# A change to a kernel

A Trainium2 kernel in raw Bass. Each change is traced through the code before it is run; then its result is given, and at the end why.

## The inputs

From the reference program:

~~~python
D_MODEL = 1024
BATCH = 1
SEQ = 256
DEPTH = 2
D_A = 512
CONV_WIDTH = 3
H_B = 4
DK_B = 128
DV_B = 128
D_BK = H_B * DK_B
D_BV = H_B * DV_B
HGRN_CHUNK = 16
G_C = 4
GC_CH = 128
D_C = G_C * GC_CH
SGU_CHUNK = 128
D_FF = 2816
N_EXPERTS = 8
TOP_K = 2
D_FF_EXPERT = 2816
N_DENSE = (DEPTH + 1) // 2
N_MOE = DEPTH // 2
N_IN = 3 * D_A + 2 * D_BK + 2 * D_BV + 2 * D_C + 3 * D_MODEL
EPS = 1e-6
LB_FLOOR = 1e-30
kernel_name = "hybrid_conv_hgrn2_gmlp_moe_adaln"
_drawn_inputs = setup_inputs
def setup_inputs(seed: int = 0) -> dict:
    key = jax.random.key(seed)
    ks = jax.random.split(key, 32)
    f32 = jnp.float32
    def nrm(k, shape, scale):
        return jax.random.normal(k, shape, f32) * scale
    return {
        "x": nrm(ks[0], (BATCH, SEQ, D_MODEL), 1.0),
        "c": nrm(ks[1], (BATCH, D_MODEL), 1.0),
        "ada_w": nrm(ks[2], (DEPTH, D_MODEL, 6 * D_MODEL), D_MODEL ** -0.5),
        "ada_b": nrm(ks[3], (DEPTH, 6 * D_MODEL), 0.02),
        "norm_mix_w": 1.0 + nrm(ks[4], (DEPTH, D_MODEL), 0.02),
        "norm_ffn_w": 1.0 + nrm(ks[5], (DEPTH, D_MODEL), 0.02),
        "w_in": nrm(ks[6], (DEPTH, D_MODEL, N_IN), D_MODEL ** -0.5),
        "conv_w": nrm(ks[7], (DEPTH, CONV_WIDTH, D_A), CONV_WIDTH ** -0.5),
        "hgrn_lb_logits": nrm(ks[8], (DEPTH, D_BK), 0.5),
        "hgrn_norm_w": 1.0 + nrm(ks[9], (DEPTH, D_BV), 0.02),
        "sgu_norm_w": 1.0 + nrm(ks[10], (DEPTH, D_C), 0.02),
        "sgu_w": nrm(ks[11], (DEPTH, G_C, SGU_CHUNK, SGU_CHUNK), SGU_CHUNK ** -0.5),
        "sgu_b": 1.0 + nrm(ks[12], (DEPTH, G_C, SGU_CHUNK), 0.1),
        "w_br_a": nrm(ks[13], (DEPTH, D_A, D_MODEL), D_A ** -0.5),
        "w_br_b": nrm(ks[14], (DEPTH, D_BV, D_MODEL), D_BV ** -0.5),
        "w_br_c": nrm(ks[15], (DEPTH, D_C, D_MODEL), D_C ** -0.5),
        "w_o": nrm(ks[16], (DEPTH, D_MODEL, D_MODEL), D_MODEL ** -0.5),
        "ffn_w1": nrm(ks[17], (N_DENSE, D_MODEL, D_FF), D_MODEL ** -0.5),
        "ffn_w3": nrm(ks[18], (N_DENSE, D_MODEL, D_FF), D_MODEL ** -0.5),
        "ffn_w2": nrm(ks[19], (N_DENSE, D_FF, D_MODEL), D_FF ** -0.5),
        "moe_router_w": nrm(ks[20], (N_MOE, D_MODEL, N_EXPERTS), D_MODEL ** -0.5),
        "moe_router_b": nrm(ks[21], (N_MOE, N_EXPERTS), 0.01),
        "moe_w1": nrm(ks[22], (N_MOE, N_EXPERTS, D_MODEL, D_FF_EXPERT), D_MODEL ** -0.5),
        "moe_w3": nrm(ks[23], (N_MOE, N_EXPERTS, D_MODEL, D_FF_EXPERT), D_MODEL ** -0.5),
        "moe_w2": nrm(ks[24], (N_MOE, N_EXPERTS, D_FF_EXPERT, D_MODEL), D_FF_EXPERT ** -0.5),
        "final_norm_w": 1.0 + nrm(ks[25], (D_MODEL,), 0.02),
    }
def setup_inputs(seed=0):
    import zlib
    import numpy as np
    out = dict(_drawn_inputs(seed))
    spreads = {}
    factors = {'hgrn_lb_logits': 3.821,
     'hgrn_norm_w': 14.009,
     'sgu_norm_w': 17.71,
     'moe_router_b': 33.455,
     'final_norm_w': 7.944,
     'norm_ffn_w': 3.29}
    for name, (base, spread) in spreads.items():
        noise = np.random.default_rng([zlib.crc32(name.encode()), seed]).standard_normal(out[name].shape)
        drawn = base * np.exp(spread * noise) if base else spread * noise
        out[name] = __import__('jax').numpy.asarray(drawn.astype(out[name].dtype))
    for name, factor in factors.items():
        out[name] = (out[name] * factor).astype(out[name].dtype)
    return out
~~~

## The kernel

This version passes the check below. Parts that the changes do not touch are left out, as marked.

~~~python
from contextlib import ExitStack
import concourse.bass as bass
from concourse import mybir
P = 128
F32 = mybir.dt.float32
F32R = mybir.dt.float32r
I32 = mybir.dt.int32
U32 = mybir.dt.uint32
U8 = mybir.dt.uint8
ALU = mybir.AluOpType
ACT = mybir.ActivationFunctionType
AX_X = mybir.AxisListType.X
T = 256
TT = T // P
D = 1024
KD = D // P
HB = 4
FF = 2816
NF = FF // P
NE = 8
# ... lines 21 to 24 left out
CAP = 128
JEX = -(-T // CAP) - 1
REX = (2 * T) // (CAP + 1)
MAXI = NE + REX
# ... lines 29 to 40 left out
PIECE = 1024
GROUPS = [list(range(4 * g, min(4 * g + 4, NF))) for g in range(-(-NF // 4))]
WIDE_ROWS = [0, 1]
TAIL, MIXED = 4, 5
HID = 2 * KD * len(WIDE_ROWS) + KD + KD // 2
NPC = HID + NF
MIXED0 = HID - KD // 2
RAW = 11
SPL = 6
# ... lines 50 to 53 left out
DIRECT = [(1, 0, 2), (1, 0, 3), (0, 0, 2)]
PRODUCTS = [piece for piece in START if piece not in DIRECT]
START_GROUPS = HEAD_GROUPS[:3]
START_UNITS = [(0, g, j) for g in START_GROUPS for j in range(2)]
EVENT_UNITS = START_UNITS[:2]
# ... lines 59 to 62 left out
NORM_SUMS = [7, 6, 11]
LAST_ROWS = 3
BANKWISE = NF - LAST_ROWS
DOWN_TAKE = [int(f % 2 == 0 and f < 2 * KD) for f in range(NF)]
# ... lines 67 to 69 left out
FFN_SUM_AT = next(p for p in range(NF // 2) if sum(FFN_TAKE[:p + 1]) >= KD) + 1
G_W1 = [8, 8, 24, 24, 36, 44]
G_END = [16, 16, 32, 32, 40, 44]
TURN_AT = {20: (0, 1), 36: (2, 3), HID: (4,)}
TURNED = [20, 20, 36, 36, HID]
ROUTE_AT = [12, 18, 24, 32]
# ... lines 76 to 81 stand in the diff
    plan = [("c", "D")] + [(("x", j), "A") for j in range(4)] + [(("vec", 0), "A")]
    for l in range(DEPTH):
        for g in HEAD_GROUPS:
            plan += [((l, g, j), "A" if g in ("f", "ab", "ac", "i", "u") else "D") for j in range(2)
                     if (l, g, j) not in EVENT_UNITS]
            if l == 0 and g == START_GROUPS[-1]:
# ... lines 88 to 93 left out
        if l == 0:
            plan += [(("ffn", j), "D") for j in range(NF)] + [(("mod", s), "D") for s in NORM_SUMS]
# ... lines 96 to 115 left out
UNITS = unit_plan()
EVENTS = event_plan()
UNIT_AT = {k: n for n, (k, _) in enumerate(UNITS)}
EVENT_AT = {k: n for n, (k, _) in enumerate(EVENTS)}
def unit_signals():
# ... lines 121 to 123 left out
    first = keys.index(START_UNITS[2])
    for key in keys[:first] + EVENT_UNITS + keys[first:]:
# ... lines 126 to 140 left out
SIGNAL, NSPLIT = unit_signals()
USED0 = NSPLIT
def dense_pieces():
# ... lines 144 to 149 left out
    for h in range(2):
        for piece in START:
            s, half, p = piece
# ... lines 153 to 207 left out
def program(nc, x, c, ada_w, ada_b, norm_mix_w, norm_ffn_w, w_in, conv_w, lb_logits, hgrn_norm_w,
# ... lines 209 to 211 left out
    with ExitStack() as ctx:
        def sb(name, shape, dt=F32):
            return ctx.enter_context(nc.sbuf_tensor(name, shape, dt))
        def sem(name):
            return ctx.enter_context(nc.semaphore(name))
        psU = [ctx.enter_context(nc.psum_tensor(f"psU{i}", [P, 512], F32)) for i in range(4)]
        psA = [ctx.enter_context(nc.psum_tensor(f"psA{i}", [P, 512], F32)) for i in range(4)]
        T_BANKS = [psA[2 * (EVENT_AT["gather0"] % 2) + j] for j in range(2)]
        Y_BANKS = [psA[2 * ((EVENT_AT["gather0"] + 1) % 2) + j] for j in range(2)]
        raw = sb("raw", [P, RAW, PIECE])
        split = sb("split", [P, SPL, 2, PIECE], F32R)
        yS = sb("yS", [P, 2, HB, T], F32R)
        with ExitStack() as dense:
            hS = dense.enter_context(nc.sbuf_tensor("hS", [P, 2, KD, T], F32R))
            merged = dense.enter_context(nc.sbuf_tensor("merged", [P, KD, T], F32))
        hidE = sb("hidE", [P, 2, NF, CAP], F32R)
        sb("spare", [P, 3 * KD * T - 2 * NF * CAP])
        xE = yS[:, :, :, :].rearrange("p a b t -> p a (b t)").rearrange("p a (k s) -> p a k s", k=KD)
        adacc = sb("adacc", [P, D])
        xT = sb("xT", [P, KD, T])
        sig = sb("sig", [P, 4, 512])
# ... lines 233 to 235 left out
        work = sb("work", [P, 10, 1024])
# ... lines 237 to 246 left out
        ident = sb("ident", [P, P])
# ... lines 248 to 250 left out
        vst = sb("vst", [P, 8])
        early = sb("early", [P, 4])
        ost = sb("ost", [P, 3, TT * HB])
        eps = sb("eps", [P, 1])
# ... lines 255 to 288 left out
        oacc = work[:, 4:6, :]
        ye = work[:, 6, :]
        scf = sc[:, :, :, :].rearrange("p a b c -> p (a b c)")
        gwT = scf[:, 0:T]
# ... lines 293 to 299 left out
        fwbc = adacc[:, :]
# ... lines 301 to 303 left out
        yrows = nc.dram_tensor("expert_rows", (YROWS, D), F32, kind="Internal").ap()
# ... lines 305 to 316 left out
        s_whole = [sem(f"whole_piece_{n}_loaded") for n in range(len(START_UNITS))]
# ... lines 318 to 340 left out
        s_a = sem("act_step")
# ... lines 342 to 345 left out
        s_vst = sem("v_stat_ready")
# ... lines 347 to 357 left out
        s_fr = sem("final_reciprocal")
# ... lines 359 to 364 left out
        s_yst = sem("expert_rows_stored")
        s_allst = sem("other_items_rows_stored")
        s_ygl = sem("expert_rows_gathered")
        s_lastg = sem("last_gates_ready")
        s_rt = sem("routing_ready")
        s_fin = sem("final_rows_ready")
        s_raw = [sem(f"piece{i}_loaded") for i in range(RAW)]
        s_mixed = [sem(f"mixed_piece{j}_first_half_loaded") for j in range(KD // 2)]
        s_hi = sem("act_high_parts")
        s_lo = sem("dve_low_parts")
        s_used = sem("pieces_used")
        s_silu = sem("hidden_silu_rows")
        s_hrow = sem("hidden_rows_ready")
        s_turn = sem("hidden_rows_turned")
        s_hhi = sem("hidden_high_ready")
        s_hlo = sem("hidden_low_ready")
        s_gath = sem("next_tokens_turned")
        s_tok = sem("first_tokens_gathered")
        s_xhi = sem("tokens_high_ready")
        s_xlo = sem("tokens_low_ready")
        s_sct = sem("scatter_results")
        s_add = sem("scatter_added")
# ... lines 387 to 392 stand in the diff
            return scale_acc if s % 6 == 4 else norm_acc.get(s, adacc[:, :])
        block = ctx.enter_context(nc.Block())
        stacks = [
            (stackA[ADA_B:ADA_B + 96, :], ada_b.rearrange("l (r p) -> (l r) p", p=P)),
            (stackA[LB_ROW:LB_ROW + 8, :], lb_logits.rearrange("l (r p) -> (l r) p", p=P)),
# ... lines 398 to 411 left out
        def _(sp):
# ... lines 413 to 418 left out
            def released(pos):
                use = PIECES[pos][0]
                if use == "split":
                    sp.wait_ge(s_lo, ordinal[pos] + 1)
# ... lines 423 to 456 left out
            def load_piece(n, k, src):
# ... lines 458 to 460 left out
                else:
                    for which in range(2):
                        half = raw[:, slot, :].rearrange("p (k w n) -> p k w n", k=2, w=2)[:, :, which, :]
                        sp.dma_start(half, src[which]).then_inc(s_raw[slot] if which else s_mixed[n - MIXED0], 16)
# ... lines 465 to 467 left out
            def first_pieces(i, e):
                for n, (k, src) in enumerate(item_sources(e)[:RAW]):
                    lower(src)
                    sp.wait_ge(s_lo, (i - 1) * NPC + (NSPLIT + NPC - RAW + n + 1))
                    load_piece(n, k, src)
            def other_pieces(i, e):
                for n, (k, src) in list(enumerate(item_sources(e)))[RAW:]:
                    lower(src)
                    sp.wait_ge(s_lo, i * NPC + (NSPLIT + n - RAW + 1))
# ... lines 477 to 485 left out
            n_items = sp.value_load(nitem[0:1, 0:1], min_val=NE, max_val=MAXI)
# ... lines 487 to 491 left out
            done = 0
# ... lines 493 to 499 left out
        def _(pool):
            step = 0
            def link(ins):
                nonlocal step
                step += 1
                ins.then_inc(s_pool, 1)
                pool.wait_ge(s_pool, step)
# ... lines 507 to 523 left out
            for j in range(1, NLEV - 1):
# ... lines 525 to 527 left out
                for back in range(2):
                    part = levels[back][:, j * P:(j + 1) * P].rearrange("p (n c h) -> p n c h", c=2, h=h)[:, :, 1 - back, :]
# ... lines 530 to 551 left out
            n_items = pool.value_load(nitem[0:1, 0:1], min_val=NE, max_val=MAXI)
# ... lines 553 to 568 left out
        def _(pe):
            units, events, pieces = [0], [0], [0]
            def open_unit(key):
                n = units[0]
                assert UNITS[n][0] == key, (key, UNITS[n])
                if n >= 4:
                    who = UNITS[n - 4][1]
                    pe.wait_ge(s_uA if who == "A" else s_uD, emptied(UNITS, n - 4, who))
                units[0] += 1
                return psU[n % 4]
# ... lines 579 to 589 left out
            def mm(o, a, b, start, stop):
                return pe.matmul(o, a, b, start=start, stop=stop, skip_group_check=True)
# ... lines 592 to 602 left out
            def project(key, chunk=None):
                for j in range(2):
                    bank = open_unit(key(j))
                    for q in range(2):
# ... lines 607 to 615 left out
                        last.then_inc(s_used, 1)
                    yield j
            def project_rows(key, back):
# ... lines 619 to 621 left out
                for q in range(4):
                    w = next_split()
                    for tt in range(TT):
                        for kk in range(2):
                            for wp, hp in ((0, 0), (1, 0), (0, 1)):
                                tokens = hS[:, hp, 2 * q + kk, tt * P:(tt + 1) * P]
                                if tt and back:
                                    tokens = h_back[:, hp, 2 * q + kk, :]
# ... lines 630 to 632 left out
                    last.then_inc(s_used, 1)
                    if q % 2:
                        yield q // 2
            def half_rows(banks, nq, x):
                for q in range(nq):
# ... lines 638 to 644 left out
                    last.then_inc(s_used, 1)
# ... lines 646 to 675 left out
            def fill(bank, count):
                for _ in range(count):
                    mm(bank[:, 0:P], ident[:, :], ones[:, :], True, True)
            def direct_piece(n):
                s, h, p = DIRECT[n]
                first = (s, h) not in [piece[:2] for piece in DIRECT[:n]]
                pos = MOD_POS[n]
                bank = psA[2 * (EVENT_AT["half", h] % 2) + 1 - s]
                pe.wait_ge(s_uD, emptied(UNITS, UNIT_AT["c"], "D"))
                pe.wait_ge(s_raw[pos % RAW], 16 * (pos // RAW + 1))
                for kk in range(2):
                    for m in range(4):
                        last = mm(bank[:, m * WIDE:(m + 1) * WIDE], raw[:, pos % RAW, (4 * kk + m) * P:(4 * kk + m + 1) * P],
                                  cact[:, 2 * p + kk:2 * p + kk + 1].to_broadcast([P, WIDE]), first and kk == 0 and m == 0, False)
                last.then_inc(s_mpc, 1)
            def half_section(s, h):
                acc = ada1 if s else adacc
                bank = psA[2 * (EVENT_AT["half", h] % 2) + 1 - s]
                first = (s, h) not in [piece[:2] for piece in DIRECT]
                pe.wait_ge(s_afree, max(i for i, piece in enumerate(PRODUCTS) if piece[:2] == (s, h)) + 1)
                for m in range(4):
                    last = mm(bank[:, m * WIDE:(m + 1) * WIDE], acc[:, (4 * h + m) * P:(4 * h + m + 1) * P], ones[:, 0:WIDE],
                              first, m == 3)
                    first = False
                last.then_inc(s_half if s else s_ev, 1)
            def stream(bank, count):
                for _ in range(count):
                    mm(bank[:, 0:T], ones[:, :], sgub[:, 0, 0:2, :].rearrange("p g t -> p (g t)"), True, True)
            def row_factors(bank):
                pe.wait_ge(s_rdiag, 1)
                for tt in range(TT):
                    last = mm(bank[:, tt * P:(tt + 1) * P], factor[:, tt, :], ident[:, :], tt == 0, tt == TT - 1)
                last.then_inc(s_ev, 1)
            def start_units():
                open_event(("half", 1))
                banks = [f_bank(j) for j in range(2)] + [open_unit(key) for key in START_UNITS[2:]]
                fill(banks[2], FILL_CHUNK)
                pe.wait_ge(s_eD, emptied(EVENTS, EVENT_AT["half", 0], "D"))
                for n in range(len(START_UNITS)):
                    pe.wait_ge(s_whole[n], 16)
                    for m in range(2):
                        for k in range(4):
                            if n == 0 and m == 0:
                                pe.wait_ge(s_hf, k + 1)
                            mm(banks[n][:, m * T:(m + 1) * T], whole(n)[:, k * 256 + m * P:k * 256 + (m + 1) * P],
                               merged[:, k, :], m == 0 and k == 0, False)
                        if n == 4 and m == 0:
                            half_section(0, 1)
                    if n == 2:
                        half_section(1, 1)
                for n in range(len(START_UNITS)):
                    w = next_split()
                    for m in range(2):
                        for kk in range(4):
                            if n == 0 and m == 0:
                                pe.wait_ge(s_h, kk + 1)
                            last = tile(banks[n][:, m * T:(m + 1) * T], w, 4 + kk, kk * 256 + m * P, False, kk == 3)
                    last.then_inc(s_used, 1)
            def level(l, j):
                if j == 0:
                    pe.wait_ge(s_uD, emptied(UNITS, UNIT_AT[(l, "q", 1)], "D"))
# ... lines 737 to 751 left out
            def sgu_mix(l):
                pe.wait_ge(s_uD, emptied(UNITS, UNIT_AT[(l, "v", 1)], "D"))
# ... lines 754 to 760 left out
            def attend(l):
                pe.wait_ge(s_eD, emptied(EVENTS, EVENT_AT[(l, "lev", NLEV - 1)], "D"))
                pe.wait_ge(s_uA, emptied(UNITS, UNIT_AT[(l, "i", 1)], "A"))
                banks = open_event((l, "o"))
                for h in range(HB):
# ... lines 766 to 769 left out
                    last = mm(banks[1][:, o], sc[:, 1, h, :], v1, False, True)
                last.then_inc(s_ev, 1)
            def turn_heads(l):
                pe.wait_ge(s_y, 3 * l + 3)
                banks = open_event((l, "yturn"))
                for h in range(HB):
                    for tt in range(TT):
                        col = (h % 2) * T + tt * P
                        last = pe.transpose(banks[h // 2][:, col:col + P], YB[:, tt * 512 + h * P:tt * 512 + (h + 1) * P],
                                            ident[:, :])
                last.then_inc(s_ev, 1)
            def mixer(l):
                if l == 0:
                    bank, _ = open_event((0, "norm1"))
                    open_event(("half", 0))
                    fill(bank, FILL_SCALE)
                    direct_piece(0)
                    direct_piece(1)
                    half_section(1, 0)
# ... lines 789 to 795 stand in the diff
                def chunk(k):
                    pe.wait_ge(s_h, 2 * KD * l + k + 1)
                lev = 0
                if l == 0:
                    turn_gating()
                    for lev in range(2):
                        level(l, lev)
                    lev = 2
# ... lines 804 to 816 left out
                for n, b in enumerate(BRANCHES):
                    for hh in range(2):
# ... lines 819 to 821 left out
                        if (n, hh) == (2, 1):
                            scale, spare0 = open_event(("ada", 6 * l + 4))
# ... lines 824 to 836 left out
                for j, q in WO_ORDER:
# ... lines 838 to 849 left out
                    last.then_inc(s_used, 1)
# ... lines 851 to 854 left out
            def dense_ffn():
                for pair in range(NF // 2):
                    banks = [open_unit(("ffn", 2 * pair + m)) for m in range(2)]
                    for which in range(2):
                        for q in range(2):
# ... lines 860 to 871 left out
                            last.then_inc(s_used, 1)
# ... lines 873 to 887 left out
                for f in range(BANKWISE):
                    pe.wait_ge(s_flo, f + 1)
                    w = next_split()
                    down(f, w, range(KD)).then_inc(s_used, 1)
                pe.wait_ge(s_flo, NF)
                ws = [next_split() for _ in range(BANKWISE, NF)]
# ... lines 894 to 905 left out
                scale = open_unit(("mod", NORM_SUMS[0]))
                ada_sum(NORM_SUMS[0], scale, range(5))
                stat_sum(stat, 1).then_inc(s_used, 1)
# ... lines 909 to 921 left out
            pe.transpose(open_unit("c")[:, 0:KD], stackC[0:KD, :], ident[0:KD, 0:KD]).then_inc(s_unit, 1)
# ... lines 923 to 936 left out
            pe.transpose(bank[:, NA_ROWS:NA_ROWS + NB_ROWS], stackB[0:NB_ROWS, :],
                         ident[0:NB_ROWS, 0:NB_ROWS]).then_inc(s_unit, 1)
# ... lines 939 to 941 left out
            def turn_rows(key, src, j):
                bank = open_unit((key, j))
                tt, half = j // 2, j % 2
# ... lines 945 to 948 left out
            pe.wait_ge(s_uD, emptied(UNITS, UNIT_AT[(1, "wo", 3)], "D"))
# ... lines 950 to 968 left out
            mm(bank[:, 2 * NE:3 * NE], ones[:, :], route[:, 0, NE:2 * NE], False, True).then_inc(s_unit, 1)
# ... lines 970 to 983 left out
            def turn_tokens(banks):
                for m in range(KD):
                    last = pe.transpose(banks[m // 4][:, (m % 4) * CAP:(m % 4 + 1) * CAP],
                                        xrow1[0:CAP, m * P:(m + 1) * P], ident[0:CAP, 0:CAP])
                return last
            def turn_gates(bank):
                for tt in range(TT):
                    last = pe.transpose(bank[0:CAP, tt * P:(tt + 1) * P], sel[:, 1, tt, :], ident[:, :])
                return last
            def scatter(j):
                tt, half = j // 2, j % 2
                mm(psU[j][:, :], gwT[0:CAP, tt * P:(tt + 1) * P], ye[0:CAP, half * 512:(half + 1) * 512],
                   True, True).then_inc(s_sct, 1)
            pe.wait_ge(s_sel, 1)
            pe.wait_ge(s_uA, emptied(UNITS, UNIT_AT[("htok", 3)], "A"))
            gather(open_event("gather0"))
            assert (units[0], events[0], pieces[0]) == (len(UNITS), len(EVENTS), NSPLIT)
# ... lines 1001 to 1024 stand in the diff
                        if r:
                            pe.wait_ge(s_hrow if which else s_silu, i * len(GROUPS) + 2)
                        for k in range(KD):
# ... lines 1028 to 1068 stand in the diff
            pe.wait_ge(s_ye, n_items + 1)
            for j in range(1, 4):
                scatter(j)
        @block.scalar
        def _(act):
            step = [0]
            def link(ins):
                step[0] += 1
                ins.then_inc(s_a, 1)
                act.wait_ge(s_a, step[0])
            split_now = [0]
            def high_parts(upto):
                for n in range(split_now[0], min(upto, NSPLIT)):
                    pos = SPLIT_POS[n]
                    act.wait_ge(s_raw[pos % RAW], 16 * (pos // RAW + 1))
                    if n >= SPL:
                        act.wait_ge(s_used, n - SPL + 1)
                    copy(split[:, n % SPL, 0, :], raw[:, pos % RAW, :]).then_inc(s_hi, 1)
                split_now[0] = max(split_now[0], min(upto, NSPLIT))
            def unit(key):
# ... lines 1089 to 1096 left out
                act.wait_ge(s_used if kind == "used" else s_unit, count)
# ... lines 1098 to 1102 left out
            def copy(o, i):
                return act.activation(o, i, ACT.Copy)
# ... lines 1105 to 1110 left out
            for j in range(4):
                copy(xT[:, 2 * j:2 * j + 2, :].rearrange("p a b -> p (a b)"), unit(("x", j))[:, :]).then_inc(s_uA, 1)
# ... lines 1113 to 1115 left out
            copy(vecs[:, :], unit(("vec", 0))[:, 0:NA_ROWS + NB_ROWS]).then_inc(s_uA, 1)
            act.wait_ge(s_lbsig, 1)
            act.activation(lbs[:, 1, 0, :], lbs[:, 1, 1, :], ACT.Sigmoid).then_inc(s_cact, 1)
            def std(o, i, n):
                return act.activation(o, i, ACT.Sqrt, scale=1.0 / n, bias=eps[:, :])
            def start_norm():
                std(vst[:, 2:4], vst[:, 0:2], D).then_inc(s_rms, 1)
                bank, _ = event((0, "norm1"))
                copy(rstd[:, :], bank[:, 0:T]).then_inc(s_eA, 1)
                for h in range(2):
                    high_parts(h)
                    act.wait_ge(s_eD, emptied(EVENTS, EVENT_AT["half", h], "D"))
                    for k in range(4 * h, 4 * h + 4):
                        act.wait_ge(s_xr, k + 1)
                        ins = act.activation(hS[:, 0, k, :] if h else merged[:, k, :], merged[:, k, :], ACT.Identity,
                                             bias=mod[:, 0, k:k + 1])
# ... lines 1132 to 1139 left out
                    if h == 0:
                        act.wait_ge(s_tri, 1)
                        for back, dst in ((0, masks), (1, masks_back)):
                            copy(dst[:, 1:NLEV - 1, :].rearrange("p j t -> p (j t)"), levels[back][:, P:1024]).then_inc(s_masks, 1)
                high_parts(4)
            def norm(l, second):
# ... lines 1146 to 1149 left out
                for j in range(4):
                    if second:
                        high_parts(SIGNAL[l, "wo", j][2] + AHEAD)
                        act.wait_ge(s_uD, emptied(UNITS, UNIT_AT[(l, "wo", j)], "D"))
# ... lines 1154 to 1157 left out
                    act.activation(sig[:, j, :], xT[:, 2 * j:2 * j + 2, :].rearrange("p a b -> p (a b)"),
                                   ACT.Square).then_inc(s_sq, 1)
                bank, _ = event((l, "norm2" if second else "norm1"))
                std(rstd[:, :], bank[:, 0:T], D).then_inc(s_eA, 1)
# ... lines 1162 to 1169 left out
            def half(buf, j):
                return buf[:, j * 512:(j + 1) * 512]
            def branch_high(l, n):
                if BRANCHES[n] == "b":
                    banks = event((l, "yturn"))
                    for h in range(HB):
                        w = NA_ROWS + HNW + HB * l + h
                        ins = act.activation(yS[:, 0, h, :], banks[h // 2][:, (h % 2) * T:(h % 2 + 1) * T], ACT.Copy,
                                             scale=vecs[:, w:w + 1])
# ... lines 1179 to 1183 left out
            def mixer(l):
# ... lines 1185 to 1220 left out
                def merged_high(i):
                    act.wait_ge(s_mt, 4 * l + i + 1)
                    copy(hS[:, 0, 2 * i:2 * i + 2, :].rearrange("p a b -> p (a b)"), spares[i % 2][:, :]).then_inc(s_mh, 1)
                for n, b in enumerate(BRANCHES):
                    if n:
                        act.wait_ge(s_used, SIGNAL[l, "y" + BRANCHES[n - 1], 3][1])
                        branch_high(l, n)
                    for j in range(4):
                        bank = unit((l, "gate" + b, j))
                        if n == 0:
                            act.wait_ge(s_uD, emptied(UNITS, UNIT_AT[(l, "g", 1)], "D"))
                        elif n == 1:
                            act.wait_ge(s_uD, emptied(UNITS, UNIT_AT[(l, "ya", j)], "D"))
                        else:
                            act.wait_ge(s_mg, 8 * l + j + 1)
                        act.activation(sig[:, j, :], bank[:, :], ACT.Sigmoid).then_inc(s_uA, 1)
# ... lines 1237 to 1245 left out
            def ffn_high(f):
                act.wait_ge(s_uD, emptied(UNITS, UNIT_AT[("ffn", f)], "D"))
                copy(hid_hi[:, f, :], sig[:, f % 4, T:2 * T]).then_inc(s_fhi, 1)
            for f in range(NF):
                bank = unit(("ffn", f))
                act.activation(sig[:, f % 4, 0:T], bank[:, 0:T], ACT.Silu).then_inc(s_sig, 1)
# ... lines 1252 to 1256 left out
            def item_high(i, n):
                pos = RAW0 + n
                act.wait_ge(s_raw[pos % RAW], i * (16 * NPC // RAW) + 16 * (pos // RAW + 1))
                if MIXED0 <= n < HID:
                    act.wait_ge(s_mixed[n - MIXED0], i * 16 + 16)
                act.wait_ge(s_used, i * NPC + (USED0 + n - SPL + 1))
                copy(split[:, (NSPLIT + n) % SPL, 0, :], raw[:, pos % RAW, :]).then_inc(s_hi, 1)
            def rows_out(key, dst, j):
                copy(dst[:, j // 2, (j % 2) * 512:(j % 2 + 1) * 512], unit((key, j))[:, :]).then_inc(s_uA, 1)
# ... lines 1266 to 1271 left out
            for j in range(2):
                copy(g2bc[:, j * 512:(j + 1) * 512], unit(("g2", j))[:, :]).then_inc(s_uA, 1)
            item_high(0, 1)
            def tokens(bank, j):
                copy(xE[:, 0, 4 * j:4 * j + 4, :].rearrange("p a b -> p (a b)"), bank[:, 0:4 * CAP]).then_inc(s_xhi, 1)
# ... lines 1277 to 1282 left out
            def item(i, first):
                def silu_rows(g):
                    width = len(GROUPS[g]) * P
                    act.wait_ge(s_used, i * NPC + (USED0 + G_W1[g]))
                    if g > 1:
                        act.wait_ge(s_hrow, i * len(GROUPS) + (g - 1))
                    act.activation(sig[0:CAP, g % 2, 0:width], psU[3 if g == MIXED else g % 2][0:CAP, 0:width],
                                   ACT.Silu).then_inc(s_silu, 1)
                def tiles_high(g):
                    tiles = GROUPS[g]
                    act.wait_ge(s_turn, i * len(GROUPS) + (g + 1))
                    copy(hidE[:, 0, tiles[0]:tiles[-1] + 1, :].rearrange("p a b -> p (a b)"),
                         T_BANKS[g % 2][:, 0:len(tiles) * CAP]).then_inc(s_hhi, 1)
                for n in range(NPC):
                    if n >= first:
                        item_high(i, n)
                    if first and n == AHEAD:
                        act.wait_ge(s_prob, 1)
                        act.activation(prob[:, 0:2], cur[:, 0:2], ACT.Sigmoid)
                        act.activation(prob[:, 2:4], cur[:, 0:2], ACT.Sigmoid, scale=-1.0).then_inc(s_prob, 1)
                    for g in range(len(GROUPS)):
                        if n == G_W1[g] - 1 + AHEAD:
                            silu_rows(g)
                        if n == (TURNED[g] if g < MIXED else HID + LAST_TURN) - 1 + AHEAD:
                            tiles_high(g)
                    if n == GATHER_AT - 1 + AHEAD:
                        act.wait_ge(s_gath, i + 1)
                        for j in range(2):
                            tokens(psU[j], j)
            item(0, 3)
            act.wait_ge(s_items, 1)
            n_items = act.value_load(nitem[0:1, 0:1], min_val=NE, max_val=MAXI)
            with act.Fori(1, n_items) as i:
# ... lines 1316 to 1328 stand in the diff
            def link(ins):
                step[0] += 1
                ins.then_inc(s_v, 1)
            def settle():
                dve.wait_ge(s_v, step[0])
            split_now = [0]
            def low_parts(upto):
                for n in range(split_now[0], min(upto, NSPLIT)):
                    dve.wait_ge(s_hi, n + 1)
                    TTN(split[:, n % SPL, 1, :], raw[:, SPLIT_POS[n] % RAW, :],
                        split[:, n % SPL, 0, :].bitcast(F32), ALU.subtract).then_inc(s_lo, 1)
                split_now[0] = max(split_now[0], min(upto, NSPLIT))
            def unit(key):
                kind, count, used = SIGNAL[key]
                upto = used + (2 if key in START_UNITS else AHEAD - 1)
# ... lines 1344 to 1349 left out
                dve.wait_ge(s_used if kind == "used" else s_unit, count)
# ... lines 1351 to 1353 left out
            def unit_done(key):
                dve.wait_ge(s_uD, emptied(UNITS, UNIT_AT[key], "D"))
# ... lines 1356 to 1359 left out
            TTN, TS, STT = dve.tensor_tensor, dve.tensor_scalar, dve.scalar_tensor_tensor
# ... lines 1361 to 1378 left out
            def product(s, k):
# ... lines 1380 to 1390 left out
                else:
                    dve.wait_ge(s_afree, n)
                    STT(acc, raw[:, pos % RAW, :], cact[:, k:k + 1], acc, ALU.mult, ALU.add).then_inc(s_afree, 1)
            def modulate(s):
                l, part = s // 6, s % 6
# ... lines 1396 to 1403 left out
                if part in (1, 4):
# ... lines 1405 to 1410 left out
                    STT(wm[:, l, second, :], dst, 1.0, vecs[:, w:w + KD], ALU.add, ALU.mult).then_inc(s_mod, 1)
            def sum_squares(n):
# ... lines 1413 to 1418 left out
                TTN(sig[:, 0, 0:T], sig[:, 0, 0:T], sig[:, 0, T:2 * T], ALU.add).then_inc(s_sqsum, 1)
# ... lines 1420 to 1512 left out
            def half(buf, j):
# ... lines 1514 to 1771 left out
            done = 0
# ... lines 1773 to 1786 left out
            done = 0
# ... lines 1788 to 1855 left out
            for tt in range(TT):
                if tt == 0:
                    dve.wait_ge(s_yst, 16)
# ... lines 1859 to 1925 left out
            def last_gates(tt):
                for k in range(2):
                    c = 2 * k + tt
                    link(TS(sel[:, 1, tt, :] if k == 0 else sel[:, 0, tt, :], slots[:, :], route[:, TMP, 4 + c:5 + c],
                            prob[:, c:c + 1], ALU.is_equal, ALU.mult))
                settle()
                TTN(sel[:, 1, tt, :], sel[:, 1, tt, :], sel[:, 0, tt, :], ALU.add).then_inc(s_lastg, 1)
# ... lines 1933 to 1940 stand in the diff
            item_low(0, 0)
            dve.wait_ge(s_uA, emptied(UNITS, len(UNITS), "A"))
            for j in range(2):
                dve.wait_ge(s_xhi, j + 1)
                tokens_low(psA[2 * (EVENT_AT["gather0"] % 2) + j], j)
                if j == 0:
                    item_low(0, 1)
            def item(i, first):
                def hidden_rows(g):
                    width = len(GROUPS[g]) * P
                    three = psU[3][0:CAP, width:2 * width] if g == MIXED else psU[2 + g % 2][0:CAP, 0:width]
                    dve.wait_ge(s_silu, i * len(GROUPS) + (g + 1))
                    s = sig[0:CAP, g % 2, 0:width]
                    dve.wait_ge(s_used, i * NPC + (USED0 + G_END[g]))
                    TTN(sig[0:CAP, 2 + g % 2, 0:width], s, three, ALU.mult).then_inc(s_hrow, 1)
                def tiles_low(g):
                    tiles = GROUPS[g]
                    dve.wait_ge(s_hhi, i * len(GROUPS) + (g + 1))
                    h_hi, h_lo = (hidE[:, part, tiles[0]:tiles[-1] + 1, :].rearrange("p a b -> p (a b)")
                                  for part in range(2))
                    TTN(h_lo, T_BANKS[g % 2][:, 0:len(tiles) * CAP], h_hi.bitcast(F32), ALU.subtract).then_inc(s_hlo, 1)
                for n in range(NPC):
                    if n >= first:
                        item_low(i, n)
                    if first and n == ROUTE_AT[0]:
                        row_numbers()
                    if first and n == ROUTE_AT[1]:
                        early_rows()
                    if first and n in ROUTE_AT[2:]:
                        last_gates(int(n == ROUTE_AT[3]))
                    if not first and n == AHEAD - 1:
                        dve.wait_ge(s_used, i * NPC + USED0)
                        dve.wait_ge(s_yst, i * 16)
                        expert_rows()
                    for g in range(len(GROUPS)):
                        if n == G_END[g] + 3:
                            hidden_rows(g)
                        if n == (TURNED[g] if g < MIXED else HID + LAST_TURN) + 3:
                            tiles_low(g)
                    if n == GATHER_AT + 4:
                        dve.wait_ge(s_xhi, i * 2 + 4)
                        for j in range(2):
                            tokens_low(psU[j], j)
            item(0, 2)
            dve.wait_ge(s_items, 1)
            n_items = dve.value_load(nitem[0:1, 0:1], min_val=NE, max_val=MAXI)
            with dve.Fori(1, n_items) as i:
                item(i, 0)
            dve.wait_ge(s_ygl, 64)
            for k in range(2):
                for tt in range(TT):
# ... lines 1992 to 2000 stand in the diff
                TTN(o, o, psU[j][:, :], ALU.add).then_inc(s_add, 1)
# ... lines 2002 to 2011 stand in the diff
        "moe_router_w", "moe_router_b", "moe_w1", "moe_w3", "moe_w2", "final_norm_w"]
def kernel(**inputs):
    import numpy as _np
    import concourse.bacc as _bacc
    from concourse import mybir as _mybir
# ... lines 2017 to 2027 left out
~~~

## The check

Each version is built for the chip and then run in the instruction-level simulator with its race detector on. The run must end, and the outputs must be finite and agree with the reference within bounds. A version can fail by a data race, a semaphore race, a deadlock, NaN or inf, wrong values, a read of memory that it has not written, or a refusal by the build. The simulator fills memory that was never written with NaN and refuses most reads of bytes that still belong to an earlier tile.

## Change 1, to the kernel above

~~~diff
--- before.py
+++ after.py
@@ -76,6 +76,7 @@
 GATHER_AT = HID + 8
 FINAL = [[slice(0, D)], [slice(0, D // 2), slice(D // 2, D)]]
 LAST_TURN = 2
+END_ROWS = 2
 FILL_NORM, FILL_LOGITS = 6, 2
 FILL_X, FILL_VEC, FILL_SCALE, FILL_SUM, FILL_SHIFT, FILL_CHUNK = 6, 8, 4, 3, 4, 6
 def unit_plan():
@@ -387,6 +388,7 @@
         s_gate = sem("last_gates_turned")
         s_ye = sem("expert_rows_ready")
         s_yfirst = sem("expert_first_half_ready")
+        s_ybank = sem("last_item_first_bank_summed")
         def f_bank(j):
             return psA[2 * (EVENT_AT["half", 0] % 2) + j]
         def accumulator(s):
@@ -789,7 +791,7 @@
                     fill(bank, FILL_SUM)
                     row_factors(bank)
                     direct_piece(2)
-                    fill(psU[UNIT_AT[START_UNITS[2]] % 4], FILL_SHIFT)
+                    fill(open_unit(START_UNITS[2]), FILL_SHIFT)
                     half_section(0, 0)
                     start_units()
                     pe.wait_ge(s_h, KD)
@@ -1001,24 +1003,26 @@
             pe.wait_ge(s_uA, emptied(UNITS, len(UNITS), "A"))
             pe.wait_ge(s_items, 1)
             n_items = pe.value_load(nitem[0:1, 0:1], min_val=NE, max_val=MAXI)
-            with pe.Fori(0, n_items) as i:
-                def piece(n, stationary, outs):
-                    pe.wait_ge(s_lo, i * NPC + (NSPLIT + n + 1))
-                    for xs, ws in ((0, 0), (0, 1), (1, 0)):
-                        for o, k, cols, first, end in outs:
-                            last = mm(o, stationary(xs, k), split[:, (NSPLIT + n) % SPL, ws, cols],
-                                      first and xs == 0 and ws == 0, end and xs == 1)
-                    last.then_inc(s_used, 1)
-                def turn(g):
-                    pe.wait_ge(s_hrow, i * len(GROUPS) + (g + 1))
-                    if g >= 2:
-                        pe.wait_ge(s_hlo, i * len(GROUPS) + (g - 1))
-                    for m in range(len(GROUPS[g])):
-                        last = pe.transpose(T_BANKS[g % 2][:, m * CAP:(m + 1) * CAP],
-                                            sig[0:CAP, 2 + g % 2, m * P:(m + 1) * P], ident[0:CAP, 0:CAP])
-                    last.then_inc(s_turn, 1)
-                def tokens(xs, k):
-                    return xE[:, xs, k, :]
+            def item_piece(i, n, stationary, outs):
+                pe.wait_ge(s_lo, i * NPC + (NSPLIT + n + 1))
+                for xs, ws in ((0, 0), (0, 1), (1, 0)):
+                    for o, k, cols, first, end in outs:
+                        last = mm(o, stationary(xs, k), split[:, (NSPLIT + n) % SPL, ws, cols],
+                                  first and xs == 0 and ws == 0, end and xs == 1)
+                return last
+            def turn(i, g):
+                pe.wait_ge(s_hrow, i * len(GROUPS) + (g + 1))
+                if g >= 2:
+                    pe.wait_ge(s_hlo, i * len(GROUPS) + (g - 1))
+                for m in range(len(GROUPS[g])):
+                    last = pe.transpose(T_BANKS[g % 2][:, m * CAP:(m + 1) * CAP],
+                                        sig[0:CAP, 2 + g % 2, m * P:(m + 1) * P], ident[0:CAP, 0:CAP])
+                last.then_inc(s_turn, 1)
+            def tokens(xs, k):
+                return xE[:, xs, k, :]
+            def hidden(xs, k):
+                return hidE[:, xs, k, :]
+            def item_hidden(i):
                 n = 0
                 for r in WIDE_ROWS:
                     for which in range(2):
@@ -1028,41 +1032,67 @@
                             if (r, which) == (0, 0) and k % 4 == 0:
                                 pe.wait_ge(s_xlo, i * 2 + (k // 4 + 1))
                             for g in TURN_AT.get(n, ()):
-                                turn(g)
-                            piece(n, tokens, [(psU[2 * which + b][0:CAP, :], k, slice(b * 512, (b + 1) * 512),
-                                               k == 0, k == KD - 1) for b in range(2)])
+                                turn(i, g)
+                            item_piece(i, n, tokens, [(psU[2 * which + b][0:CAP, :], k, slice(b * 512, (b + 1) * 512),
+                                               k == 0, k == KD - 1) for b in range(2)]).then_inc(s_used, 1)
                             n += 1
                 for which in range(2):
                     pe.wait_ge(s_hrow if which else s_silu, i * len(GROUPS) + 3)
                     for q in range(KD // 2):
                         for g in TURN_AT.get(n, ()):
-                            turn(g)
-                        piece(n, tokens, [(psU[2 * which][0:CAP, :], 2 * q + kk, slice(kk * 512, (kk + 1) * 512),
-                                           q == 0 and kk == 0, q == KD // 2 - 1 and kk == 1) for kk in range(2)])
+                            turn(i, g)
+                        item_piece(i, n, tokens, [(psU[2 * which][0:CAP, :], 2 * q + kk, slice(kk * 512, (kk + 1) * 512),
+                                           q == 0 and kk == 0, q == KD // 2 - 1 and kk == 1) for kk in range(2)]).then_inc(s_used, 1)
                         n += 1
                 pe.wait_ge(s_hrow, i * len(GROUPS) + 4)
                 for q in range(KD // 2):
-                    piece(n, tokens, [(psU[3][0:CAP, :], 2 * q + kk, slice(kk * 512, (kk + 1) * 512),
-                                       q == 0 and kk == 0, q == KD // 2 - 1 and kk == 1) for kk in range(2)])
+                    item_piece(i, n, tokens, [(psU[3][0:CAP, :], 2 * q + kk, slice(kk * 512, (kk + 1) * 512),
+                                       q == 0 and kk == 0, q == KD // 2 - 1 and kk == 1) for kk in range(2)]).then_inc(s_used, 1)
                     n += 1
                 for g in TURN_AT[n]:
-                    turn(g)
+                    turn(i, g)
                 pe.wait_ge(s_ye, i + 1)
-                for f in range(NF):
+            def item_down(i):
+                n = HID
+                for f in range(NF - END_ROWS):
                     if f == LAST_TURN:
-                        turn(len(GROUPS) - 1)
+                        turn(i, len(GROUPS) - 1)
                     if n == GATHER_AT:
                         pe.wait_ge(s_xld, (i + 1) * 16)
                         turn_tokens(psU[0:2]).then_inc(s_gath, 1)
                     if f % 4 == 0:
                         pe.wait_ge(s_hlo, i * len(GROUPS) + (f // 4 + 1))
-                    piece(n, lambda xs, k: hidE[:, xs, k, :],
-                          [(Y_BANKS[half][0:CAP, :], f, slice(half * 512, (half + 1) * 512), f == 0, f == NF - 1)
-                           for half in range(2)])
+                    item_piece(i, n, hidden, [(Y_BANKS[half][0:CAP, :], f, slice(half * 512, (half + 1) * 512), f == 0, False)
+                                              for half in range(2)]).then_inc(s_used, 1)
                     n += 1
+            def end_row(wait, n, halves):
+                pe.wait_ge(s_lo, wait)
+                f = n - HID
+                for xs, ws in ((0, 0), (0, 1), (1, 0)):
+                    for half in halves:
+                        last = mm(Y_BANKS[half][0:CAP, :], hidden(xs, f),
+                                  split[:, (NSPLIT + n) % SPL, ws, half * 512:(half + 1) * 512], False, f == NF - 1 and xs == 1)
+                return last
+            def item(i):
+                item_hidden(i)
+                item_down(i)
+            item(0)
+            with pe.Fori(0, n_items - 1) as i:
+                pe.wait_ge(s_hlo, i * len(GROUPS) + len(GROUPS))
+                for n in range(NPC - END_ROWS, NPC):
+                    end_row(i * NPC + (NSPLIT + n + 1), n, range(2)).then_inc(s_used, 1)
+                item(i + 1)
+            pe.wait_ge(s_lastg, 2)
+            turn_gates(psU[2]).then_inc(s_gate, 1)
+            pe.wait_ge(s_hlo, n_items * len(GROUPS))
+            for half in range(2):
+                for n in range(NPC - END_ROWS, NPC):
+                    done = end_row(n_items * NPC + (NSPLIT - NPC + n + 1), n, (half,))
+                    if half:
+                        done.then_inc(s_used, 1)
+                if half == 0:
+                    done.then_inc(s_ybank, 1)
             pe.wait_ge(s_xlo, n_items * 2 + 2)
-            pe.wait_ge(s_lastg, 2)
-            turn_gates(psU[0]).then_inc(s_gate, 1)
             pe.wait_ge(s_gate, 2)
             pe.wait_ge(s_yfirst, n_items)
             scatter(0)
@@ -1316,13 +1346,18 @@
                 item(i, 0)
             std(early[:, 0:1], eps[:, :], 1)
             act.wait_ge(s_gate, 1)
-            copy(gwT[0:CAP, :], psU[0][0:CAP, 0:T]).then_inc(s_gate, 1)
+            copy(gwT[0:CAP, :], psU[2][0:CAP, 0:T]).then_inc(s_gate, 1)
             for tt in range(TT):
-                act.wait_ge(s_add, 2 * tt + 2)
-                act.activation(work[:, 8 + tt, :], oacc[:, tt, :], ACT.Square, accum_out=vst[:, tt:tt + 1]).then_inc(s_a, 1)
-                step[0] += 1
-                act.wait_ge(s_a, step[0])
-                std(vst[:, 2 + tt:3 + tt], vst[:, tt:tt + 1], D).then_inc(s_vst, 1)
+                for part in range(2):
+                    o = slice(part * 512, (part + 1) * 512)
+                    act.wait_ge(s_add, 2 * tt + part + 1)
+                    link(act.activation(work[:, 8 + tt, o], oacc[:, tt, o], ACT.Square,
+                                        accum_out=vst[:, 2 * tt + part:2 * tt + part + 1]))
+                    if part == 0:
+                        link(act.activation(vst[:, 6 + tt:7 + tt], vst[:, 2 * tt:2 * tt + 1], ACT.Identity, scale=1.0 / D,
+                                            bias=eps[:, :]))
+                act.activation(vst[:, 4 + tt:5 + tt], vst[:, 2 * tt + 1:2 * tt + 2], ACT.Sqrt, scale=1.0 / D,
+                               bias=vst[:, 6 + tt:7 + tt]).then_inc(s_vst, 1)
         @block.vector
         def _(dve):
             step = [0]
@@ -1933,8 +1968,8 @@
             def tokens_low(bank, j):
                 x_hi, x_lo = (xE[:, part, 4 * j:4 * j + 4, :].rearrange("p a b -> p (a b)") for part in range(2))
                 TTN(x_lo, bank[:, 0:4 * CAP], x_hi.bitcast(F32), ALU.subtract).then_inc(s_xlo, 1)
-            def expert_rows():
-                for part in range(2):
+            def expert_rows(parts=range(2)):
+                for part in parts:
                     o = slice(part * 512, (part + 1) * 512)
                     TTN(ye[0:CAP, o], Y_BANKS[part][0:CAP, :], g2bc[0:CAP, o],
                         ALU.mult).then_inc(s_ye if part else s_yfirst, 1)
@@ -1992,9 +2027,11 @@
                     c = 2 * k + tt
                     link(STT(oacc[:, tt, :], yg[:, c, :], prob[:, c:c + 1], oacc[:, tt, :], ALU.mult, ALU.add))
                 settle()
+            dve.wait_ge(s_yst, n_items * 16)
+            dve.wait_ge(s_ybank, 1)
+            expert_rows(range(1))
             dve.wait_ge(s_used, n_items * NPC + USED0)
-            dve.wait_ge(s_yst, n_items * 16)
-            expert_rows()
+            expert_rows(range(1, 2))
             for j in range(4):
                 dve.wait_ge(s_sct, j + 1)
                 o = oacc[:, j // 2, (j % 2) * 512:(j % 2 + 1) * 512]
@@ -2002,10 +2039,10 @@
             dve.wait_ge(s_fw, 16)
             for tt in range(TT):
                 dve.wait_ge(s_vst, 2 * TT + tt + 1)
-                dve.reciprocal(vst[:, 4 + tt:5 + tt], vst[:, 2 + tt:3 + tt]).then_inc(s_fr, 1)
+                dve.reciprocal(early[:, 2 + tt:3 + tt], vst[:, 4 + tt:5 + tt]).then_inc(s_fr, 1)
                 dve.wait_ge(s_fr, 1 + tt)
                 for o in FINAL[tt]:
-                    STT(oacc[:, tt, o], oacc[:, tt, o], vst[:, 4 + tt:5 + tt], fwbc[:, o], ALU.mult,
+                    STT(oacc[:, tt, o], oacc[:, tt, o], early[:, 2 + tt:3 + tt], fwbc[:, o], ALU.mult,
                         ALU.mult).then_inc(s_fin, 1)
 _INS = ["x", "c", "ada_w", "ada_b", "norm_mix_w", "norm_ffn_w", "w_in", "conv_w", "hgrn_lb_logits", "hgrn_norm_w",
         "sgu_norm_w", "sgu_w", "sgu_b", "w_br_a", "w_br_b", "w_br_c", "w_o", "ffn_w1", "ffn_w3", "ffn_w2",
~~~

### Trace

1. The hunks in order.
- `END_ROWS = 2` is a new constant.
- `s_ybank` is a new semaphore.
- In `mixer(0)`, `fill(psU[UNIT_AT[START_UNITS[2]] % 4], FILL_SHIFT)` becomes `fill(open_unit(START_UNITS[2]), FILL_SHIFT)`. It touches the counter `units` and one psU bank.
- The PE item loop becomes helpers `item_piece`, `turn`, `item_hidden`, `item_down`, `end_row` and `item`. Item 0 is peeled, `Fori(0, n_items - 1)` follows, and the last two rows of the last item run per bank of `Y_BANKS`.
- `turn_gates` moves before those rows and to psU[2].
- The ACT tail reads psU[2] and takes the squares in halves, using vst columns 0 to 7.
- `expert_rows` takes `parts`.
- The DVE tail splits the two halves and waits on `s_ybank`.
- The reciprocal goes to `early[:, 2 + tt:3 + tt]`.

2. The new `open_unit` call. The function reads `n = units[0]`, then `assert UNITS[n][0] == key, (key, UNITS[n])`, possibly waits, then `units[0] += 1` and `return psU[n % 4]`. It is not a lookup: every call consumes one entry of the plan. The old line computed the bank from `UNIT_AT` and left the counter alone.

3. First call by hand. Let N = UNIT_AT[START_UNITS[2]]. In the old code the first opening of this key was in `start_units`, and its assert held, so the counter stood at N there. Between the changed line and that point stand `half_section(0, 0)` and `open_event(("half", 1))`. `half_section` takes its bank from psA and opens no unit. `open_event` is used with the separate EVENTS plan. So the counter is N at the changed line, the assert holds, the wait for N - 4 is queued, and the counter becomes N + 1.

4. Is the second opening removed elsewhere? `start_units` is printed in full and no hunk touches it. It still has `banks = [f_bank(j) for j in range(2)] + [open_unit(key) for key in START_UNITS[2:]]`. `START_GROUPS` has 3 groups and `START_UNITS` has 6 keys, so the slice holds keys 2, 3, 4 and 5, and key 2 is opened again.
- Hunk offsets agree: the third hunk goes from old line 789 to new 791, after two added lines, and the fourth from 1001 to 1003. Nothing between them changed length, and `start_units` lies before old line 789 with the offset still two.

5. Second call by hand. The counter is N + 1, the key is `START_UNITS[2]`. What is `UNITS[N + 1][0]`? The old comprehension opened keys 2, 3, 4, 5 with consecutive counters N to N + 3, and its asserts held. So `UNITS[N + 1][0]` is `START_UNITS[3]`, that is (0, g, 1) against the asked (0, g, 0). The comparison is false and Python raises AssertionError with the pair as message. This happens while the PE block is traced, before any instruction runs.

6. Could a duplicate entry in the plan save it? `unit_plan` is untouched by the diff, and step 5 fixes entry N + 1 from the old program. No missing line can alter that. Even without this assert, `assert (units[0], events[0], pieces[0]) == (len(UNITS), len(EVENTS), NSPLIT)` would find one unit too many.

7. The rotated PE loop, for the record.
- `item_down` runs f = 0 to 19, and `end_row` runs f = 20 and 21.
- In-loop wait for trip 0, first end row: `0 * NPC + NSPLIT + (NPC - 2) + 1`, the old value for item 0.
- The last trip i = n_items - 2 finishes item n_items - 2, then runs item n_items - 1.
- The tail waits `n_items * NPC + (NSPLIT - NPC + n + 1)`, which is the last item's value.
- HID = 32 + 8 + 4 = 44 and NPC = 66.
- Each item gives 44 + 20 + 2 = 66 increments of `s_used`, and in the tail only half 1 increments, twice. The count closes.

8. Do the hidden columns for f = 20, 21 exist when read? They are group 5, and `pe.wait_ge(s_hlo, i * len(GROUPS) + len(GROUPS))` covers six groups. The old f = 20 row waited for the same number.

9. `s_ybank`. After half 0 of both rows, the last matmul increments it. DVE waits `s_ybank` 1 and reads `Y_BANKS[0]` while PE writes `Y_BANKS[1]`. These are separate psum tensors of [P, 512] fp32, one 2 KiB bank each. The Trainium skill's PSUM page forbids two engines only on the same bank and quadrant, so this pair is allowed. Matmuls complete in program order by its TensorE page, so the one increment covers both rows. `ye` is guarded by the `s_yst` wait moved ahead of the first write.

10. `turn_gates(psU[2])`. The bank's last reader is DVE's `hidden_rows` for even g (group 4 reads psU[3]) and ACT's `silu_rows` for none but psU[g % 2]; psU[2] was also overwritten by the second half of MIXED and read for group 5's three-product. `turn(i, 5)` waits `s_hrow` for all six groups, before the gates. Scatter 2 into psU[2] comes after `s_gate` 2, set by the ACT copy. Closed.

11. ACT tail. For tt = 0 the sums go to vst 0 and 1, the partial to 6 and the root to 4. For tt = 1 they go to 2, 3, 7 and 5. All fit [P, 8]. Each accumulator read follows a `link` wait, and the root is sqrt(s1/D + s0/D + eps), the same quantity. `s_vst` still rises once per tt, and DVE's reciprocal waits for it. `early` columns 2 and 3 fit [P, 4]; other users of them lie in lines left out.

12. Weighing. The rotated loop, bank split and statistics all trace clean on the printed lines. The double opening of `START_UNITS[2]` stops the program's construction on every schedule, before the simulator could meet anything else. The forecast is a refusal when the kernel is built, by the assert in `open_unit`.

Verdict before the run: the build refuses it (chance of passing: 3 in 100).

### Result

The version was refused by the build.

~~~text
AssertionError: ((0, 'q', 0), ((0, 'q', 1), 'D'))
  line 941, in _: mixer(0)
  line 796, in mixer: start_units()
  line 713, in start_units: banks = [f_bank(j) for j in range(2)] + [open_unit(key) for key in START_UNITS[2:]]
  line 575, in open_unit: assert UNITS[n][0] == key, (key, UNITS[n])
~~~

## Trying a fix

Steps 4 and 5 found this. The message's asked key is `(0, 'q', 0)`, which is `START_UNITS[2]`; the plan's entry is `(0, 'q', 1)`, key 3. The repair must open once and hand that bank to `start_units`, keeping the change's earlier wait before the fill.

~~~diff
--- before.py
+++ after.py
@@ -709,7 +709,7 @@
                     last = mm(bank[:, tt * P:(tt + 1) * P], factor[:, tt, :], ident[:, :], tt == 0, tt == TT - 1)
                 last.then_inc(s_ev, 1)
-            def start_units():
+            def start_units(shift):
                 open_event(("half", 1))
-                banks = [f_bank(j) for j in range(2)] + [open_unit(key) for key in START_UNITS[2:]]
+                banks = [f_bank(j) for j in range(2)] + [shift] + [open_unit(key) for key in START_UNITS[3:]]
                 fill(banks[2], FILL_CHUNK)
                 pe.wait_ge(s_eD, emptied(EVENTS, EVENT_AT["half", 0], "D"))
@@ -792,7 +792,8 @@
                     row_factors(bank)
                     direct_piece(2)
-                    fill(open_unit(START_UNITS[2]), FILL_SHIFT)
+                    shift = open_unit(START_UNITS[2])
+                    fill(shift, FILL_SHIFT)
                     half_section(0, 0)
-                    start_units()
+                    start_units(shift)
                     pe.wait_ge(s_h, KD)
                 def chunk(k):
~~~

Each of keys 2 to 5 is now opened once and in plan order, so the counter matches both asserts. `banks` still has six entries. The wait for unit N - 4 only moves earlier, to an early input unit that likely needs nothing from this fill. The remaining risk is what the refusal hid: the rotated item loop, the earlier gate turn, and left-out users of `early`, `vst` and the memory under `gwT`. Most of that traces clean. Chance of passing: 77 in 100.

The patched version passed the check.

The run confirms that the double opening was the only fault the check found; the patched version was not run on a chip. The patch cures it and gives up no part of the change. Restoring the `psU[...]` index in `mixer(0)` would also mend it, but undo that hunk. The forecast guessed, with "likely", that the earlier wait is harmless. No run tested the rotated loop, gate turn or statistics hunks alone.

## Why change 1 failed

The rule is the kernel's own assert in `open_unit`: units are opened once each, in plan order, because every call also advances the counter. Before the change, the fill took its bank by indexing `psU[UNIT_AT[START_UNITS[2]] % 4]`, which leaves the counter alone, so the opening in `start_units` was the first and only one of its key.

On a chip. The build refuses this version, so no program exists and nothing reaches a chip.

The trace in hindsight. The trace's forecast was right, by the real cause. Step 5 decided it.

Step 10 is false in three places. "group 4 reads psU[3]": `MIXED` is 5, so group 4 reads psU[2] and group 5 reads psU[3]. "ACT's `silu_rows` for none but psU[g % 2]": for g = 5 it reads psU[3]. "psU[2] was also overwritten by the second half of MIXED and read for group 5's three-product": that product is in psU[3], and group 4's is psU[2]'s last use before the gates. The closing still holds, since `turn(i, 5)` waits for all six `s_hrow` counts.

Step 11 left other users of `early` open in unprinted lines. The patched version keeps the loop, bank and statistics edits, and it passed the check with all of them together.

To carry over. When a pure index into a bank table is replaced by a call that also advances a plan counter, list every other call that opens the same key and run the counter through to the next assert.
